# A change to a kernel

A Trainium2 kernel in Tile. Each change is traced through the code before it is run; then its result is given, and at the end why.

## The inputs

From the reference program:

~~~python
D_MODEL = 1024
BATCH = 1
SEQ = 512
DEPTH = 2
DEC_BATCH = 8
DEC_SEQ = 1
PAST_LEN = 1024
PAGE_SIZE = 128
RET_HEADS = 4
RET_DK = 64
RET_DV = 128
RET_CHUNK = 128
ATT_HEADS = 4
KV_HEADS = 2
HEAD_DIM = 64
WINDOW = 128
ATT_BLOCK = 128
CONV_CH = 256
CONV_K = 31
FFN_DIM = 2816
EPS = 1e-6
NEG_INF = -1e30
SPLITS = (RET_HEADS * RET_DK, RET_HEADS * RET_DK, RET_HEADS * RET_DV, RET_HEADS * RET_DV,
          ATT_HEADS * HEAD_DIM, KV_HEADS * HEAD_DIM, KV_HEADS * HEAD_DIM, 2 * CONV_CH)
IN_DIM = sum(SPLITS)
MIX_DIM = RET_HEADS * RET_DV + ATT_HEADS * HEAD_DIM + CONV_CH
kernel_name = 'hymba_style_retention_swa_conformer_step'
_drawn_inputs = setup_inputs
def setup_inputs(seed: int = 0) -> dict:
    key = jax.random.key(seed)
    ks = iter(jax.random.split(key, 32))
    f32 = jnp.float32
    def nrm(shape, scale):
        return jax.random.normal(next(ks), shape, f32) * scale
    def gain(shape):
        return 1.0 + nrm(shape, 0.1)
    swa_buf = min(WINDOW, PAST_LEN)
    return {
        'x_prompt': nrm((BATCH, SEQ, D_MODEL), 1.0),
        'x_sample': nrm((DEC_BATCH, DEC_SEQ, D_MODEL), 1.0),
        'state_ret': nrm((DEPTH, DEC_BATCH, RET_HEADS, RET_DK, RET_DV), 0.5),
        'cache_k_win': nrm((DEPTH, DEC_BATCH, swa_buf, KV_HEADS, HEAD_DIM), 1.0),
        'cache_v_win': nrm((DEPTH, DEC_BATCH, swa_buf, KV_HEADS, HEAD_DIM), 1.0),
        'state_conv': nrm((DEPTH, DEC_BATCH, CONV_K - 1, CONV_CH), 0.5),
        'ffn1_norm': gain((DEPTH, D_MODEL)),
        'ffn1_wg': nrm((DEPTH, D_MODEL, FFN_DIM), D_MODEL ** -0.5),
        'ffn1_wu': nrm((DEPTH, D_MODEL, FFN_DIM), D_MODEL ** -0.5),
        'ffn1_wd': nrm((DEPTH, FFN_DIM, D_MODEL), FFN_DIM ** -0.5),
        'mix_norm': gain((DEPTH, D_MODEL)),
        'w_in': nrm((DEPTH, D_MODEL, IN_DIM), D_MODEL ** -0.5),
        'ret_norm_g': gain((DEPTH, RET_HEADS, RET_DV)),
        'q_norm_g': gain((DEPTH, HEAD_DIM)),
        'k_norm_g': gain((DEPTH, HEAD_DIM)),
        'sinks': nrm((DEPTH, ATT_HEADS), 0.5),
        'conv_w': nrm((DEPTH, CONV_K, CONV_CH), CONV_K ** -0.5),
        'conv_b': nrm((DEPTH, CONV_CH), 0.02),
        'conv_ln_g': gain((DEPTH, CONV_CH)),
        'conv_ln_b': nrm((DEPTH, CONV_CH), 0.02),
        'conv_pw': nrm((DEPTH, CONV_CH, CONV_CH), CONV_CH ** -0.5),
        'w_out': nrm((DEPTH, MIX_DIM, D_MODEL), MIX_DIM ** -0.5),
        'ffn2_norm': gain((DEPTH, D_MODEL)),
        'ffn2_wg': nrm((DEPTH, D_MODEL, FFN_DIM), D_MODEL ** -0.5),
        'ffn2_wu': nrm((DEPTH, D_MODEL, FFN_DIM), D_MODEL ** -0.5),
        'ffn2_wd': nrm((DEPTH, FFN_DIM, D_MODEL), FFN_DIM ** -0.5),
    }
def setup_inputs(seed=0):
    import zlib
    import numpy as np
    out = dict(_drawn_inputs(seed))
    spreads = {}
    factors = {'q_norm_g': 3.873, 'sinks': 8.0, 'conv_b': 3.648, 'conv_ln_b': 7.222}
    for name, (base, spread) in spreads.items():
        noise = np.random.default_rng([zlib.crc32(name.encode()), seed]).standard_normal(out[name].shape)
        drawn = base * np.exp(spread * noise) if base else spread * noise
        out[name] = __import__('jax').numpy.asarray(drawn.astype(out[name].dtype))
    for name, factor in factors.items():
        out[name] = (out[name] * factor).astype(out[name].dtype)
    return out
~~~

## The kernel

This version passes the check below. Parts that the changes do not touch are left out, as marked.

~~~python
import math
from contextlib import ExitStack
import numpy as np
import concourse.bass as bass
import concourse.tile as tile
from concourse import mybir
from concourse._compat import with_exitstack
F32 = mybir.dt.float32
F32R = mybir.dt.float32r
AF = mybir.ActivationFunctionType
ALU = mybir.AluOpType
AX = mybir.AxisListType
DEPTH, D, SEQ, NB = 2, 1024, 512, 8
KD = D // 128
NT = SEQ + NB
HN = NT // 2
FFN = 2816
NF = FFN // 128
PAIRED = (5, 6, 7, 9, 10, 11, 13, 14, 15, 17, 18, 20, 21)
GROUPS = ((0, 8, True), (8, 16, True), (16, 22, False))
JP = 4
CK = 31
EPS = 1e-6
UNIT = 2 * NT
CT = 8
PC = JP * 128
PRODUCTS = ("a11", "s1", "s2", "a12", "s3", "s4", "a22")
LNEXP, SILU = "natural_log_exp_and_others", "silu_and_others"
P_OFF, P_COLS = {}, 0
for _n, _w in (
    ("ffn1_norm", KD), ("mix_norm", KD), ("ffn2_norm", KD), ("ret_g", 4), ("q_g", 1), ("k_g", 1),
    ("sinks", 4), ("sink32", 1), ("conv_w", 2 * CK), ("conv_b", 2), ("ln_g", 2), ("ln_b", 2),
):
    P_OFF[_n] = P_COLS
    P_COLS += _w
C_OFF, C_COLS = {}, 0
for _n, _w in (
    ("ident", 128), ("kdec", 4), ("cd", 2), ("gs", 2), ("bias", 1024), ("decT", 512), ("qdec", 256), ("bias32", 128),
    ("blk64", 128),
):
    C_OFF[_n] = C_COLS
    C_COLS += _w
C_MIX = C_OFF["bias"]
def shape_constants():
    c = np.zeros((128, C_COLS), np.float64)
    def put(name, a):
        a = np.asarray(a, np.float64)
        a = a.reshape(a.shape[0], -1)
        c[: a.shape[0], C_OFF[name] : C_OFF[name] + a.shape[1]] = a
    h = np.arange(4)
    lg = np.log1p(-np.exp2(-5.0 - h))
    slope = np.exp2(-2.0 * (h + 1.0))
    p = np.arange(128)
    put("ident", np.eye(128))
    j, i = p[:, None, None], p[None, None, :]
    put("decT", np.where(i >= j, 0.125 * np.exp(-lg[None, [0, 2, 1, 3], None] * (j + 1)), 0.0))
    head = 2 * np.arange(2)[None, :] + (p // 64)[:, None]
    put("qdec", np.exp(lg[head][:, :, None] * (i + 1)))
    put("kdec", 0.125 * np.exp(lg[None, :] * (127 - p[:, None])))
    put("cd", np.exp(lg[head] * 128))
    put("gs", np.exp(lg[head]))
    dist = p[:, None, None] + 128 - np.arange(256)[None, None, :]
    put("bias", np.where((dist >= 0) & (dist < 128), -slope[None, :, None] * dist, -1e30))
    r = np.arange(32)
    put("bias32", -slope[r // 8][:, None] * ((128 - p) % 128)[None, :])
    put("blk64", ((p // 64)[:, None] == (p // 64)[None, :]) / 64.0)
    return c.astype(np.float32)
ORDER = """
CG0 al nrm h nrm pw l nrm pw h nrm l nrm CG0 rd RK0 CG0 CA0 h RK0 l CA1 CA0 h CG0 t l t t t CG1 t h t l t t t t CA1 t
RV1 h CG1 t CG1 l t t t t RV2 h t t RV1 l t t t t RV3 t RV1 h t RV2 l t t t t t RK1 h l t RV3 RV2 t ts ts RV1 RK1 t h
l RV2 RV1 RK1 RK1 RV2 RQ0 RK1 CG1 t t t t RQ0 t t h t l t t t t RQ1 RV3 RV0 h RQ1 qr l t t t t t RG0 t h t RV0 l t t t
RG0 t t RV0 AQ0 h t RG0 l t t t t AQ1 h AQ0 l t t RV0 h RV3 AQ1 RV3 RV0 t ri2 t AQ1 rv ri0 rv AQ1 RK0 cv ri0 AQ0 AQ0
rl AK0 AQ1 cv ri2 AQ1 rs0 cv RK0 rs0 AQ1 l h rs1 AV0 l rs1 AK0 AK0 RG1 h AK0 AV0 l AV0 rm RG1 h RG1 l AQ0 rm rm cv AQ0
RG2 AQ0 cv qs cv RG3 h RG2 cv l RG2 cv h RG3 AV0 RG3 cv AV0 RK0 kv cv kv cv kv AK0 l AK0 ri2 AK0 AK0 ri0 ri2 s1 ri0 n0
n2 s1 n1 n0 n3 s0 n3 n2 s0 n0 n1 n0 s3 s1 g0 n2 s1 n1 n2 g0 s1 n1 g2 n3 g1 s1 g1 g0 n3 g3 s0 s1 sa s2 g2 s3 g1 g3 s3
s1 s1 g2 g3 s0 s0 s1 sa a0 s3 s3 s2 a1 sa a0 s2 sa a2 a1 h s2 s2 l s3 a2 a3 s3 sa s3 a3 h sa s0 l s3 sa s0 s3 s0 sa s0
s2 a4 s0 s2 a5 a4 a6 a5 sa h s2 a6 a7 s2 s2 b0 l h l b1 b0 b0 b1 b0 b0 b2 h b0 b1 b1 b2 b1 b2 b1 b2 b3 l b4 h b3 b3 l
b2 b3 b5 b4 b3 b2 b4 b3 b4 b6 h b5 b5 l b4 b5 b7 a7 b6 b5 b4 b5 b6 b6 b7 b6 b7 b6 b7 b7 b7
""".split()
START = "x0 h0 x1 s0 s1 h1 x2 x3 s2 h2 x4 s3 x5 s4 h3 x6 s5 x7 s6 s7 c2".split()
OUT = dict(a=("R0", "R1", "R2", "R3"), b=("A0", "A1", "C0", "C1"))
def ffn_steps():
    steps = [("hidden", f) for f in range(NF)]
    for n, g in reversed(list(enumerate(GROUPS))):
        steps.insert(min(g[1] + 1, NF), ("down", n))
    return steps
def ffn_tiles(first, gate, up):
    return [(o, k) for k in range(KD) for o in (gate, up)] if first else [(o, k) for o in (gate, up) for k in range(KD)]
def streams():
    w_in = [n for i, n in enumerate(ORDER) if len(n) == 3 and n[:2].isupper() and n not in ORDER[:i]]
    w_out = [(r, int(n[1])) for i, n in enumerate(ORDER) if n[0] in OUT and n[1:].isdigit() and n not in ORDER[:i] for r in OUT[n[0]]]
    return w_in, w_out
MIX_CHUNKS = (len(streams()[0]) * KD + len(streams()[1])) // CT
RAW = 4
@with_exitstack
def step_kernel(ctx: ExitStack, tc: tile.TileContext, io: dict):
    nc = tc.nc
    def pool(name, bufs, **kw):
        return ctx.enter_context(tc.tile_pool(name=name, bufs=bufs, **kw))
    const = pool("const", 1)
    wraw = pool("wraw", RAW)
    wspl = pool("wspl", 3)
    units = pool("units", 22)
    work = pool("work", 6)
    small = pool("small", 1)
    psum = pool("psum", 4, space=bass.MemoryType.PSUM)
    dram = pool("dram", 2, space=bass.MemoryType.DRAM)
    x = const.tile([128, KD, NT], F32, name="x")
    xh = const.tile([128, KD, NT], F32R, name="xh")
    xl = const.tile([128, KD, NT], F32R, name="xl")
    acc = const.tile([128, NT], F32, name="acc")
    R = const.tile([128, NT], F32, name="R")
    Rd = const.tile([128, 2, NT], F32, name="Rd")
    par = const.tile([128, DEPTH, P_COLS], F32, name="par")
    cc = const.tile([128, C_MIX], F32, name="cc")
    mixc = []
    epst = const.tile([128, 1], F32, name="epst")
    ones = {}
    def cst(name, *shape):
        n = int(np.prod(shape))
        c = C_OFF[name]
        if c < C_MIX:
            a = cc[:, c : c + n]
        else:
            c -= C_MIX
            a = mixc[c // 1024][:, c % 1024 : c % 1024 + n]
        if len(shape) == 2:
            a = a.rearrange("p (a b) -> p a b", a=shape[0])
        return a
    def prm(l, name, i=0, n=1):
        o = P_OFF[name] + i
        return par[:, l, o : o + n]
    ident = cst("ident", 128)
    def v2(t):
        return t.rearrange("p (a b) -> p a b", a=2)
    def unit(dt=F32):
        return units.tile([128, UNIT], dt, tag="m", name="m")
    def load_mix_constants():
        mixc[:] = [unit() for _ in range(2)]
        for t, a in zip(mixc, io["cm"]):
            nc.gpsimd.dma_start(t[:, :1024], a)
    def wt(name, n=NT, dt=F32, bufs=None):
        return work.tile([128, n], dt, tag="t", name=name)
    def ptile():
        return psum.tile([128, 2, 512], F32, tag="o", name="o")
    NCH = io["w"].shape[0]
    seq, slot = [], [0]
    def add_chunks(n):
        for _ in range(n):
            seq.append(("chunk", chunk[0]))
            slot.append(slot[-1] + 2)
            chunk[0] += 1
    def add_products(n):
        for _ in range(n):
            for name in PRODUCTS:
                seq.append((name, chunk[0]))
                slot.append(slot[-1] + 1)
            chunk[0] += 2
    chunk = [0]
    for _ in range(DEPTH):
        for part in range(3):
            if part == 1:
                add_chunks(MIX_CHUNKS)
                continue
            for step, n in ffn_steps():
                if step == "hidden" and n in PAIRED:
                    add_products(1)
                elif step == "hidden":
                    add_chunks(2 * KD // CT)
                elif GROUPS[n][2]:
                    add_products(KD // 2)
# ... lines 172 to 175 left out
    at, nxt, loaded, pending = [0, 0], [0], [0], []
    def load(dma=True):
        while loaded[0] < NCH and (loaded[0] < RAW or loaded[0] - RAW in done):
            i = loaded[0]
            loaded[0] += 1
            raw[i] = wraw.tile([128, CT * 128], F32, tag="w", name="w")
            if dma:
                nc.sync.dma_start(raw[i], io["w"][i])
    def sums(u):
# ... lines 185 to 191 left out
        (a21, a11), (a22, a12) = ((raw[j][:, :PC], raw[j][:, PC:]) for j in (i, i + 1))
        if name == "s1":
            nc.vector.tensor_add(Rd[:, 0, :PC], a21, a22)
        elif name == "s2":
            nc.vector.tensor_sub(a21, a21, a11)
            nc.vector.tensor_add(Rd[:, 1, :PC], a21, a22)
        elif name == "s4":
            nc.vector.tensor_sub(Rd[:, 0, :PC], a12, Rd[:, 1, :PC])
    def source(u):
        name, i = seq[u]
        if name == "chunk":
            return raw[i]
        if name[0] == "a":
            return dict(a11=raw[i][:, PC:], a12=raw[i + 1][:, PC:], a22=raw[i + 1][:, :PC])[name]
        return raw[i][:, :PC] if name == "s3" else Rd[:, int(name == "s2"), :PC]
    def parts_of(u):
        tag = ("wh", "wl")
        if seq[u][0] == "chunk":
            return tuple(wspl.tile([128, CT * 128], F32R, tag=t, name=t) for t in tag)
        t = tag[slot[u] % 2]
        w = wspl.tile([128, CT * 128], F32R, tag=t, name=t)
        return w[:, :PC], w[:, PC:]
    def split_hi():
        u = nxt[0]
        if u < len(seq):
            nxt[0] += 1
            load()
            sums(u)
            spl[u] = parts_of(u)
            nc.scalar.copy(spl[u][0], source(u))
            pending.append(u)
    def split_lo(n=9):
        for u in pending[:n]:
            h, lo = spl[u]
            nc.vector.tensor_sub(lo, source(u), h.bitcast(F32))
            name, i = seq[u]
            if name in ("chunk", "s3", "a22"):
                done.add(i + (name == "a22"))
                load()
        del pending[:n]
    def ahead(u):
        old = len(pending)
        while nxt[0] < len(seq) and slot[nxt[0] + 1] - slot[u] <= 6:
            split_hi()
        if seq[u][0] == "chunk":
            split_lo()
        else:
            split_lo(old)
            sums(nxt[0])
            sums(nxt[0] + 1)
    def next_tile(look=True):
        u, c = at
        if c == 0 and look:
            ahead(u)
        at[:] = (u, c + 1) if c + 1 < CT else (u + 1, 0)
        s = slice(c * 128, (c + 1) * 128)
        return spl[u][0][:, s], spl[u][1][:, s]
# ... lines 249 to 252 left out
        at[0] = u + 1
# ... lines 254 to 262 left out
    def mm3(o, w, vh, vl, first, last):
        for i, (a, b) in enumerate(((w[0], vl), (w[0], vh), (w[1], vh))):
            for s in range(2):
                nc.tensor.matmul(
                    o[:, s, :HN], lhsT=a, rhs=b[:, s * HN : (s + 1) * HN],
                    start=first and i == 0, stop=last and i == 2,
                )
    act = [None]
    def table(name):
        if act[0] != name:
            nc.scalar.preload_act_table_set(name)
            act[0] = name
    def split(h, lo, src):
        nc.scalar.copy(h, src)
        nc.vector.tensor_sub(lo, src, h.bitcast(F32))
    def colsum(o, w, parts):
        for i, v in enumerate(parts):
            for s in range(2):
                nc.tensor.matmul(
                    o[:, s, :HN], lhsT=w, rhs=v[:, s * HN : (s + 1) * HN],
                    start=i == 0, stop=i == len(parts) - 1,
                )
    def run(parts):
        for _ in parts:
            pass
    def rsqrt(out, o):
        m = o[:, :, :HN]
        y0, t = wt("y0"), wt("nt")
        table(LNEXP)
        nc.scalar.activation(v2(y0), m, AF.Ln, bias=epst)
        nc.scalar.activation(y0, y0, AF.Exp, scale=-0.5)
        nc.scalar.activation(t, y0, AF.Square, scale=math.sqrt(0.5))
        yield
        nc.vector.scalar_tensor_tensor(v2(t), m, epst[:, :1], v2(t), op0=ALU.add, op1=ALU.mult)
        nc.vector.scalar_tensor_tensor(out, t, 1.5, y0, op0=ALU.subtract, op1=ALU.mult, reverse0=True)
    def prep(l, gain, k):
# ... lines 299 to 304 left out
        yield
        s = acc if k == 0 else wt("sq")
        nc.scalar.activation(s, x[:, k], AF.Square)
        yield
# ... lines 309 to 311 left out
    def norm():
        ah, al = wt("ah", dt=F32R), wt("al", dt=F32R)
        nc.scalar.copy(ah, acc)
        yield
        nc.vector.tensor_sub(al, acc, ah.bitcast(F32))
        yield
        o = ptile()
        colsum(o, ones[1024], (ah, al))
        yield
        yield from rsqrt(R, o)
        yield
    waiting = []
    def advance():
        while waiting:
            try:
                next(waiting[0])
                return True
            except StopIteration:
                del waiting[0]
    def flush():
        while advance():
            pass
    def gated(t, u):
        table(SILU)
        nc.scalar.activation(t, t, AF.Silu)
        yield
        nc.vector.tensor_mul(u, u, t)
        yield
    def hidden(norm, first):
        og, ou = ptile(), ptile()
        for i, (o, k) in enumerate(ffn_tiles(first, og, ou)):
            mm3(o, next_tile(), xh[:, k], xl[:, k], k == 0, k == KD - 1)
            if i % 2:
                advance()
        if first:
            run(norm)
        t, u = wt("t"), wt("u")
        nc.vector.tensor_mul(v2(t), og[:, :, :HN], v2(R))
        nc.vector.tensor_mul(v2(u), ou[:, :, :HN], v2(R))
        return t, u
    def sums4(u, w):
        (b11, b12), (b21, b22) = ((z[:, :HN], z[:, HN:]) for z in (u, w))
        nc.vector.tensor_sub(b22, b12, b22)
        nc.vector.tensor_sub(b12, b12, b11)
        nc.vector.tensor_sub(b11, b11, b22)
        nc.vector.tensor_sub(b21, b21, b11)
        return u, w
    MEET = dict(a11=(0, 0), a12=(0, 1), s4=(0, 2), s2=(1, 0), s1=(1, 1), a22=(1, 2), s3=(1, 3))
    def meet(b, t):
        return {n: (b, t)[i][c] for n, (i, c) in MEET.items()}
    def halves(h, lo):
        return [tuple(z[:, i * HN : (i + 1) * HN] for z in (h, lo)) for i in range(4)]
    def sum_parts(th, tl, u, w):
        sums4(u, w)
        yield
        for i, src in enumerate((u, w)):
            nc.scalar.copy(th[:, i * NT : (i + 1) * NT], src)
        yield
        for i, src in enumerate((u, w)):
            c = slice(i * NT, (i + 1) * NT)
            nc.vector.tensor_sub(tl[:, c], src, th[:, c].bitcast(F32))
        yield
    def input_sums(l, name, j, xs):
        th, tl = unit(F32R), unit(F32R)
        e, o = 2 * j, 2 * j + 1
        b = [tuple(z[:, k, h * HN : (h + 1) * HN] for z in (xh, xl)) for k, h in ((e, 0), (o, 0), (o, 1))]
        xs.append(meet(b, halves(th, tl)))
        xg = wt("xg"), wt("xg")
        for t, k in zip(xg, (e, o)):
            nc.scalar.activation(t, x[:, k], AF.Copy, scale=prm(l, name, k))
        yield
        yield from sum_parts(th, tl, *xg)
# ... lines 384 to 397 left out
    def two_parts(u, hs):
        h = v2(unit(F32R))
        hs.append((h[:, 0], h[:, 1]))
        nc.scalar.copy(h[:, 0], u)
        yield
        nc.vector.tensor_sub(h[:, 1], u, h[:, 0].bitcast(F32))
        yield
    def seven(blocks, late, last, early=None):
# ... lines 406 to 409 left out
        advance()
        product("s1", m5, blocks, True)
        if early:
            early(m5)
        advance()
        product("s2", c22, blocks, False)
        nc.scalar.copy(c12, c22)
        advance()
        product("a12", c11, blocks, False)
        advance()
        product("s3", c22, blocks, False)
        nc.scalar.copy(c21, c22)
        advance()
# ... lines 423 to 428 left out
    def pair_down(m, blocks):
        def add(half, src, i=0, n=2):
            d = x[:, m + i : m + i + n, half * HN : (half + 1) * HN]
            nc.vector.scalar_tensor_tensor(d, src, 0.5, d, op0=ALU.mult, op1=ALU.add)
        def late(c12, c22, m5):
            add(1, c22.unsqueeze(1), 1, 1)
            add(1, c12.unsqueeze(1), 0, 1)
            add(1, m5.unsqueeze(1).to_broadcast([128, 2, HN]))
        seven(blocks, late, lambda one: add(0, one[:, :, :HN]))
    def pair_hidden(blocks):
        t, u, v = wt("t"), wt("u"), wt("v")[:, :HN]
        def late(c12, c22, m5):
            for d, c in ((t, c12), (u, c22)):
                nc.vector.tensor_add(d[:, HN:], c, v)
                nc.vector.tensor_mul(d[:, HN:], d[:, HN:], R[:, HN:])
        def last(one):
            for i, d in enumerate((t, u)):
                nc.vector.tensor_mul(d[:, :HN], one[:, i, :HN], R[:, :HN])
        seven(blocks, late, last, lambda m5: nc.scalar.copy(v, m5))
        return t, u
# ... lines 449 to 482 left out
    def mix(l, after):
        ret, att, conv = {}, {}, {}
        rk = small.tile([128, 20], F32, tag="rt", name="rt")
        rt, kdr = rk[:, :4], rk[:, 4:].rearrange("p (c h) -> p c h", c=4)
        su = small.tile([128, 80], F32, tag="su", name="su")
        vs, ks = su[:, :32].rearrange("p (h b) -> p h b", h=4), su[:, 32:48].rearrange("p (a b) -> p a b", a=2)
        qs = su[:, 48:80].rearrange("p (a b e) -> p a b e", a=2, e=2)
        nc.gpsimd.memset(qs, 0.0)
        pw = (const.tile([128, 512], F32R, tag="pwh", name="pwh"), const.tile([128, 512], F32R, tag="pwl", name="pwl"))
        pwr = wt("pwr")[:, :512]
        nc.sync.dma_start(pwr, io["pw"][l])
        def two(t):
            return t[:, :UNIT].rearrange("p (c t) -> p c t", c=2)
        def get(d, key, make):
            if key not in d:
                d[key] = make()
            return d[key]
        def in_tile():
            o = ptile()
            for k in range(KD):
                mm3(o, next_tile(False), xh[:, k], xl[:, k], k == 0, k == KD - 1)
            return o
        def turn(o, src, n=4):
            for c in range(n):
                nc.tensor.transpose(o[:, 0, c * 128 : (c + 1) * 128], src[:, c * 128 : (c + 1) * 128], ident)
        def pw_split():
            if l == 0:
                nc.vector.tensor_copy(ones[64], cst("blk64", 128))
            nc.scalar.copy(pw[0], pwr)
            yield
            nc.vector.tensor_sub(pw[1], pwr, pw[0].bitcast(F32))
            yield
        def decayed():
            for a in range(2):
                nc.vector.tensor_mul(
                    Rd[:, a, :SEQ].rearrange("p (c t) -> p c t", c=4), R[:, :SEQ].rearrange("p (c t) -> p c t", c=4),
                    cst("qdec", 2, 128)[:, a].unsqueeze(1).to_broadcast([128, 4, 128]),
                )
                nc.vector.tensor_copy(Rd[:, a, SEQ:], R[:, SEQ:])
            yield
        def token_scales():
            o = ptile()
            for c in range(4):
                nc.tensor.transpose(
                    o[:, 0, 32 * c : 32 * c + 32], R[:32, c * 128 : (c + 1) * 128], ident[:32, :32]
                )
            yield
            nc.vector.tensor_copy(rt, o[:, 0, :128].rearrange("p (c r) -> p c r", c=4)[:, :, 0])
            nc.vector.tensor_mul(
                kdr, rt.unsqueeze(2).to_broadcast([128, 4, 4]), cst("kdec", 4).unsqueeze(1).to_broadcast([128, 4, 4])
            )
            yield
        def conv_a(c):
            o = in_tile()
            yield
            if c == 0:
                conv["y"] = two(unit())
            u = unit()
            ub = u[:, : 30 + SEQ]
            flat = u[:, 30 + SEQ : 30 + SEQ + NB * CK]
            us = flat.rearrange("p (b t) -> p b t", b=NB)
            nc.gpsimd.memset(ub[:, :30], 0.0)
            nc.sync.dma_start(flat, io["s_conv"][l, c])
            a = wt("ca")
            nc.vector.scalar_tensor_tensor(v2(a), o[:, :, :HN], 0.5, v2(R), op0=ALU.mult, op1=ALU.mult)
            conv[c] = a, ub, us, flat
            yield
        def conv_g(c):
            o = in_tile()
            yield
            g = wt("cg")
            nc.vector.tensor_mul(v2(g), o[:, :, :HN], v2(R))
            yield
            table(SILU)
            nc.scalar.activation(g, g, AF.Tanh, scale=0.5)
            yield
            a, ub, us, flat = conv[c]
            nc.vector.scalar_tensor_tensor(ub[:, 30:], g[:, :SEQ], 1.0, a[:, :SEQ], op0=ALU.add, op1=ALU.mult)
            nc.vector.scalar_tensor_tensor(us[:, :, 30], g[:, SEQ:], 1.0, a[:, SEQ:], op0=ALU.add, op1=ALU.mult)
            nc.gpsimd.dma_start(io["o_convp"][l, c], ub[:, SEQ:])
            nc.gpsimd.dma_start(io["o_convs"][l, c], flat)
            yield
        def conv_taps():
            for c in range(2):
                y = conv["y"][:, c]
                ub, us = conv[c][1:3]
                bias = prm(l, "conv_b", c)
                for j in range(CK):
                    w = prm(l, "conv_w", c * CK + j)
                    if j == 0:
                        nc.vector.tensor_scalar(y[:, :SEQ], ub[:, :SEQ], w, bias, op0=ALU.mult, op1=ALU.add)
                    else:
                        nc.vector.scalar_tensor_tensor(
                            y[:, :SEQ], ub[:, j : j + SEQ], w, y[:, :SEQ], op0=ALU.mult, op1=ALU.add
                        )
                    yield
                t = wt("cs")[:, : NB * CK].rearrange("p (b t) -> p b t", b=NB)
                w = prm(l, "conv_w", c * CK, CK).unsqueeze(1).to_broadcast([128, NB, CK])
                nc.vector.tensor_mul(t, us, w)
                nc.vector.reduce_sum(y[:, SEQ:], t, axis=AX.X)
                nc.vector.tensor_scalar(y[:, SEQ:], y[:, SEQ:], bias, None, op0=ALU.add)
                yield
        def conv_rest():
            y = conv["y"]
            o = ptile()
            colsum(o, ones[256], [y[:, 0], y[:, 1]])
            yield
            yc = two(unit())
            for c in range(2):
                nc.vector.tensor_sub(v2(yc[:, c]), v2(y[:, c]), o[:, :, :HN])
            yield
            nc.scalar.activation(y, yc, AF.Square)
            yield
            o = ptile()
            colsum(o, ones[256], [y[:, 0], y[:, 1]])
            yield
            r = wt("lnr")
            yield from rsqrt(r, o)
            for c in range(2):
                nc.vector.tensor_mul(y[:, c], yc[:, c], r)
            yield
            hi, lo = two(unit(F32R)), two(unit(F32R))
            table(SILU)
            for c in range(2):
                nc.scalar.activation(
                    y[:, c], y[:, c], AF.Silu, scale=prm(l, "ln_g", c), bias=prm(l, "ln_b", c)
                )
                nc.scalar.copy(hi[:, c], y[:, c])
            yield
            for c in range(2):
                nc.vector.tensor_sub(lo[:, c], y[:, c], hi[:, c].bitcast(F32))
            yield
            os = []
            for m in range(2):
                o = ptile()
                os.append(o)
                for k in range(2):
                    s = slice(k * 256 + m * 128, k * 256 + m * 128 + 128)
                    mm3(o, (pw[0][:, s], pw[1][:, s]), hi[:, k], lo[:, k], k == 0, k == 1)
            yield
            hl = two(unit(F32R)), two(unit(F32R))
            for m, o in enumerate(os):
                nc.scalar.copy(v2(hl[0][:, m]), o[:, :, :HN])
            yield
            for m, o in enumerate(os):
                nc.vector.tensor_sub(v2(hl[1][:, m]), o[:, :, :HN], v2(hl[0][:, m]).bitcast(F32))
            conv["o"] = hl
            yield
        def att_load():
            for n in "kv":
                att[n + "flat"] = t = unit()[:, :1024]
                att[n + "new"] = t.rearrange("p (b j) -> p b j", b=NB)
                nc.sync.dma_start(t, io["c_" + n][l])
            m = att["m"] = unit()
            att["vtk"] = m[:, :512].rearrange("p (c d) -> p c d", c=4)
            nc.gpsimd.memset(m[:, 512:768], 0.0)
            yield
        def att_qk(g):
            o = in_tile()
            yield
            a = wt("az")
            nc.vector.tensor_mul(v2(a), o[:, :, :HN], v2(R))
            yield
            s, hl = wt("asq"), two(unit(F32R))
            nc.scalar.activation(s, a, AF.Square)
            nc.scalar.copy(hl[:, 0], s)
            yield
            nc.vector.tensor_sub(hl[:, 1], s, hl[:, 0].bitcast(F32))
            yield
            o = ptile()
            colsum(o, ones[64], (hl[:, 0], hl[:, 1]))
            yield
            r = wt("ar")
            yield from rsqrt(r, o)
            if g is not None:
                q = get(att, "q", lambda: two(unit()))[:, g]
                nc.vector.scalar_tensor_tensor(q, a, qg8[:, l : l + 1], r, op0=ALU.mult, op1=ALU.mult)
                yield
                return
            kT = att["k"] = unit()[:, :NT]
            nc.vector.scalar_tensor_tensor(kT, a, prm(l, "k_g"), r, op0=ALU.mult, op1=ALU.mult)
            yield
            nc.scalar.copy(att["knew"][:, :, 0], kT[:, SEQ:])
            nc.gpsimd.dma_start(io["o_kp"][l], kT[:, SEQ - 128 : SEQ])
            nc.gpsimd.dma_start(io["o_ks"][l], att["kflat"])
            yield
        def att_v():
            o = in_tile()
            yield
            av = unit()[:, :NT]
            nc.scalar.copy(v2(av), o[:, :, :HN])
            yield
            nc.vector.tensor_mul(av[:, SEQ:], av[:, SEQ:], R[:, SEQ:])
            yield
            o = ptile()
            turn(o, av)
            nc.tensor.transpose(o[:NB, 1, :128], av[:, SEQ:], ident)
            yield
            for c in range(4):
                nc.scalar.activation(
                    att["vtk"][:, c], o[:, 0, c * 128 : (c + 1) * 128], AF.Copy, scale=rt[:, c : c + 1]
                )
            nc.gpsimd.dma_start(io["o_vp"][l], att["vtk"][:, 3])
            vs = small.tile([NB, 128], F32, tag="vs", name="vs")
            nc.scalar.copy(vs, o[:NB, 1, :128])
# ... lines 688 to 690 left out
        def att_out():
            return get(att, "o", lambda: (two(unit(F32R)), two(unit(F32R))))
        def neg_max(out, scores, bias, nsink, ng):
            nc.vector.tensor_tensor_reduce(
                out, scores, bias, scale=-1.0, scalar=nsink, op0=ALU.add, op1=ALU.min, accum_out=ng
            )
        def att_prompt(n):
            nh = 1 if n == 0 else 2
            nk, c0 = 128 * nh, max(n - 1, 0)
            st = small.tile([128, 16], F32, tag=f"st{n % 2}", name="st")
            ng, den, es = (st[:, 4 * i : 4 * i + 4] for i in range(3))
            o = ptile()
            sc = o.rearrange("p a (b s) -> p (a b) s", b=2)
            for h in range(4):
                v, g = h // 2, h % 2
                s = slice(64 * v, 64 * v + 64)
                nc.tensor.matmul(
                    sc[:, h, :nk], lhsT=att["q"][s, g, n * 128 : (n + 1) * 128],
                    rhs=att["k"][s, c0 * 128 : c0 * 128 + nk], start=True, stop=True,
                )
            yield
            P = unit()[:, : 4 * nk].rearrange("p (h s) -> p h s", h=4)
# ... lines 713 to 737 left out
            PT = unit()
# ... lines 739 to 741 left out
            for g in range(2):
                for v in range(2):
                    for s in range(nh):
                        i = (2 * v + g) * nh + s
                        nc.tensor.matmul(
                            o[64 * v : 64 * v + 64, 0, g * 128 : (g + 1) * 128],
                            lhsT=att["vtk"][:, c0 + s, 64 * v : 64 * v + 64], rhs=PT[:, i * 128 : (i + 1) * 128],
                            start=s == 0, stop=s == nh - 1,
                        )
# ... lines 751 to 757 left out
        def att_sample_q():
            qsm = att["m"][:, 512:768]
            for h in range(4):
                v, g = h // 2, h % 2
                s = slice(64 * v, 64 * v + 64)
                nc.scalar.copy(qsm[s, h * 8 : h * 8 + 232 : 33], att["q"][s, g, SEQ:])
            yield
        def att_sample():
            st = small.tile([32, 4], F32, tag="st32", name="st32")
            ng, den, es = (st[:, i : i + 1] for i in range(3))
            p32 = small.tile([32, 128], F32, tag="p32", name="p32")
# ... lines 769 to 826 left out
        def ret_v(h):
            o = in_tile()
            yield
            vT = wt("vT")
            nc.scalar.copy(v2(vT), o[:, :, :HN])
            yield
            nc.vector.tensor_mul(vs[:, h], vT[:, SEQ:], R[:, SEQ:])
            yield
            o = ptile()
            turn(o, vT)
            yield
            vtk = get(
                ret, "vtk", lambda: [unit()[:, :1024].rearrange("p (c h v) -> p c h v", c=2, h=4) for _ in range(2)]
            )
            for c in range(4):
                nc.scalar.activation(
                    vtk[c // 2][:, c % 2, h], o[:, 0, c * 128 : (c + 1) * 128], AF.Copy, scale=rt[:, c : c + 1]
                )
            yield
        def ret_vs():
            o = ptile()
            nc.tensor.transpose(o[:32, 0, :128], vs.rearrange("p h b -> p (h b)"), ident)
            yield
            vst = small.tile([32, 128], F32, tag="p32", name="vst")
            nc.scalar.copy(vst, o[:32, 0, :128])
            sc = ret["sc"] = dram.tile([32, 128], F32, tag="sc", name="sc")
            nc.gpsimd.dma_start(sc, vst)
            yield
        def ret_load():
            ret["sflat"] = [unit()[:, :1024] for _ in range(2)]
            ret["s0"] = [t.rearrange("p (b v) -> p b v", b=NB) for t in ret["sflat"]]
            ret["vb"] = [unit()[:, :1024].rearrange("p (b v) -> p b v", b=NB) for _ in range(2)]
            for a in range(2):
                nc.sync.dma_start(ret["sflat"][a], io["s_ret"][l, a])
                for e in range(2):
                    h, s = 2 * a + e, slice(64 * e, 64 * e + 64)
                    nc.gpsimd.dma_start(
                        ret["vb"][a][s], ret["sc"][8 * h : 8 * h + 8].partition_broadcast(64)
                    )
            yield
        def ret_state(a):
            s0, vb = ret["s0"][a], ret["vb"][a]
            kb = ks[:, a].unsqueeze(2).to_broadcast([128, NB, 128])
            nc.vector.scalar_tensor_tensor(vb, vb, 0.125, kb, op0=ALU.mult, op1=ALU.mult)
            yield
            nc.vector.scalar_tensor_tensor(s0, s0, cst("gs", 2)[:, a : a + 1], vb, op0=ALU.mult, op1=ALU.add)
            nc.gpsimd.dma_start(io["o_rets"][l, a], ret["sflat"][a])
            yield
        def ret_kv():
            kv = [ptile() for _ in range(2)]
            for c in range(4):
                for h in range(4):
                    a, e = divmod(h, 2)
                    nc.tensor.matmul(
                        kv[c // 2][64 * e : 64 * e + 64, c % 2, a * 128 : (a + 1) * 128],
                        lhsT=ret["ktk"][:, c, 64 * h : 64 * h + 64], rhs=ret["vtk"][c // 2][:, c % 2, h],
                        start=True, stop=True,
                    )
            yield
            S = ret["S"] = unit()[:, :1024].rearrange("p (c a v) -> p c a v", c=4, a=2)
            nc.scalar.copy(S[:, 0], kv[0][:, 0, :256].rearrange("p (a v) -> p a v", a=2))
            yield
            for c in range(1, 4):
                for a in range(2):
                    nc.vector.scalar_tensor_tensor(
                        S[:, c, a], S[:, c - 1, a], cst("cd", 2)[:, a : a + 1],
                        kv[c // 2][:, c % 2, a * 128 : (a + 1) * 128], op0=ALU.mult, op1=ALU.add,
                    )
            for e in range(2):
                nc.gpsimd.dma_start(
                    io["o_retp"][l].rearrange("(a e) d v -> e d a v", e=2)[e], S[64 * e : 64 * e + 64, 3]
                )
            yield
        def ret_q(a):
            o = in_tile()
            yield
            q = get(ret, "q", lambda: two(unit()))[:, a]
            nc.vector.tensor_mul(v2(q), o[:, :, :HN], v2(Rd[:, a]))
            yield
        def ret_sample_q():
            for e in range(2):
                s = slice(64 * e, 64 * e + 64)
                nc.scalar.copy(qs[s, :, :, e], ret["q"][s, :, SEQ:])
            yield
        def ret_prompt(c0):
            o = ptile()
            sc = o.rearrange("p e (i a t) -> p e i a t", i=2, a=2)
            for i in range(2):
                t = slice((c0 + i) * 128, (c0 + i + 1) * 128)
                for h in range(4):
                    a, e = divmod(h, 2)
                    s = slice(64 * e, 64 * e + 64)
                    nc.tensor.matmul(
                        sc[:, e, i, a], lhsT=ret["kT"][s, a, t], rhs=ret["q"][s, a, t], start=True, stop=True
                    )
            yield
            au = unit()[:, :1024].rearrange("p (i e a t) -> p i e a t", i=2, e=2, a=2)
            for i in range(2):
                nc.vector.scalar_tensor_tensor(
                    au[:, i], sc[:, :, i], rt[:, c0 + i : c0 + i + 1],
                    cst("decT", 512).rearrange("p (e a t) -> p e a t", e=2, a=2), op0=ALU.mult, op1=ALU.mult,
                )
            yield
            o = ptile()
            oo = o.rearrange("p e (i a t) -> p e i a t", i=2, a=2)
            for i in range(2):
                c = c0 + i
                for a in range(2):
                    for e in range(2):
                        nc.tensor.matmul(
                            oo[:, e, i, a], lhsT=ret["vtk"][c // 2][:, c % 2, 2 * a + e], rhs=au[:, i, e, a],
                            start=i == 0 and a == 0, stop=c == 0, skip_group_check=True,
                        )
            for i in range(2):
                c = c0 + i
                t = slice(c * 128, (c + 1) * 128)
                for a in range(2):
                    for e in range(2):
                        s = slice(64 * e, 64 * e + 64)
                        if c:
                            nc.tensor.matmul(
                                oo[:, e, i, a], lhsT=ret["S"][s, c - 1, a], rhs=ret["q"][s, a, t],
                                start=False, stop=True, skip_group_check=True,
                            )
            yield
            for a in range(2):
                t = ret_o(a)[:, :, c0 * 128 : (c0 + 2) * 128]
                nc.scalar.copy(t.rearrange("p e (i t) -> p e i t", i=2), oo[:, :, :, a])
            yield
        def ret_o(a):
            return get(ret, ("oT", a), lambda: two(unit()))
        def ret_sample():
            o = ptile()
            for a in range(2):
                for b in range(NB):
                    i = a * 16 + 2 * b
                    nc.tensor.matmul(
                        o[:, 0, i : i + 2], lhsT=ret["s0"][a][:, b], rhs=qs[:, a, b], start=True, stop=True
                    )
                yield
            for a in range(2):
                nc.scalar.copy(
                    ret_o(a)[:, :, SEQ:], o[:, 0, 16 * a : 16 * a + 16].rearrange("p (b e) -> p e b", e=2)
                )
            yield
        def ret_norm(h):
            oT = ret_o(h // 2)[:, h % 2]
            s = wt("rsq")
            nc.scalar.activation(s, oT, AF.Square)
            yield
            o = ptile()
            colsum(o, ones[128], [s])
            yield
            r = wt("rr")
            yield from rsqrt(r, o)
            nc.vector.scalar_tensor_tensor(oT, oT, prm(l, "ret_g", h), r, op0=ALU.mult, op1=ALU.mult)
            yield
        def ret_gate(h):
            o = in_tile()
            yield
            sg = get(ret, ("g", h // 2), lambda: two(unit()))[:, h % 2]
            nc.vector.tensor_mul(v2(sg), o[:, :, :HN], v2(R))
            yield
            table(SILU)
            nc.scalar.activation(sg, sg, AF.Silu)
            yield
        def ret_out(h):
            sg, oT = ret["g", h // 2][:, h % 2], ret_o(h // 2)[:, h % 2]
            nc.vector.tensor_mul(sg, sg, oT)
            yield
            hi, lo = ret["hl", h] = xh[:, h], xl[:, h]
            nc.scalar.copy(hi, sg)
            yield
            nc.vector.tensor_sub(lo, sg, hi.bitcast(F32))
            yield
        def row_input(name):
            j = int(name[1])
            if name[0] == "R":
                return ret["hl", j]
            h_, l_ = (att if name[0] == "A" else conv)["o"]
            return h_[:, j], l_[:, j]
        def out(names, m, last):
            o = ptile()
            for i, n in enumerate(names):
                mm3(o, next_tile(False), *row_input(n), i == 0, i == len(names) - 1)
            yield
            nc.vector.tensor_add(v2(x[:, m]), v2(x[:, m]), o[:, :, :HN])
            yield
            if last:
                yield from after(m)
        def chunk_hi():
            while True:
                split_hi()
                yield
        def chunk_lo():
            while True:
                split_lo(1)
                yield
        steps = dict(
            h=chunk_hi(), l=chunk_lo(), nrm=norm(), pw=pw_split(), rd=decayed(), ts=token_scales(), t=conv_taps(),
            cv=conv_rest(), al=att_load(), AK0=att_qk(None), AV0=att_v(), qs=att_sample_q(), qr=ret_sample_q(), sa=att_sample(),
            rv=ret_vs(), rl=ret_load(), kv=ret_kv(), rm=ret_sample(), ri0=ret_prompt(0), ri2=ret_prompt(2),
        )
        for i in range(KD):
            steps.update({n + str(i): out(rows, i, n == max(OUT)) for n, rows in OUT.items()})
        for i in range(4):
            steps.update({
                f"RV{i}": ret_v(i), f"RG{i}": ret_gate(i), f"n{i}": ret_norm(i), f"g{i}": ret_out(i),
                f"s{i}": att_prompt(i),
            })
        for i in range(2):
            steps.update({
                f"CA{i}": conv_a(i), f"CG{i}": conv_g(i), f"AQ{i}": att_qk(i), f"RK{i}": ret_k(i),
                f"RQ{i}": ret_q(i), f"rs{i}": ret_state(i),
            })
        for name in ORDER:
            next(steps[name])
    ctx.enter_context(tc.manual_schedule())
    nc.vector.memset(epst, EPS)
    nc.scalar.dma_start(par, io["par"])
    load(False)
    spl[0], spl[1] = parts_of(0), parts_of(1)
    nxt[0] = 2
    done.update((0, 1))
    def load_x(a, b):
        nc.sync.dma_start(x[:, a:b], io["x"][a:b].rearrange("k p t -> p k t"))
    def half(f, i):
        s = slice(i % 2 * 512, i % 2 * 512 + 512)
        f(i // 2, s)
    def half_load(i, s):
        nc.sync.dma_start(raw[i][:, s], io["w"][i][:, s])
    def half_split(i, s):
        split(spl[i][0][:, s], spl[i][1][:, s], raw[i][:, s])
    load_x(0, 1)
    half(half_load, 0)
    load_x(1, 2)
    half(half_load, 1)
    load_x(2, 4)
    half(half_load, 2)
    load_x(4, 6)
    half(half_load, 3)
    load_x(6, 8)
    nc.sync.dma_start(raw[2], io["w"][2])
    nc.sync.dma_start(cc, io["cc"])
    nc.sync.dma_start(raw[3], io["w"][3])
    onef = wt("onef")[:, :128]
    nc.vector.memset(onef, 1.0 / 1024)
    ones[1024] = const.tile([128, 128], F32R, tag="one1024", name="one1024")
    nc.vector.tensor_copy(ones[1024], onef)
    ones[64] = const.tile([128, 128], F32R, tag="one64", name="one64")
    for n in (256, 128):
        ones[n] = const.tile([128, 128], F32, tag=f"one{n}", name=f"one{n}")
        nc.vector.memset(ones[n], 1.0 / n)
    nsink = const.tile([128, DEPTH, 5], F32, name="nsink")
    nc.vector.tensor_scalar(nsink, par[:, :, P_OFF["sinks"] : P_OFF["sinks"] + 5], -1.0, None, op0=ALU.mult)
    qg8 = const.tile([128, DEPTH], F32, name="qg8")
    for l in range(DEPTH):
        nc.vector.tensor_scalar(qg8[:, l : l + 1], prm(l, "q_g"), 0.125, None, op0=ALU.mult)
    table(LNEXP)
    parts = [prep(0, "ffn1_norm", k) for k in range(KD)]
    for step in START:
        if step[0] == "h":
            half(half_split, int(step[1]))
        elif step[0] == "c":
            split_hi()
            split_lo()
        elif step[0] == "x":
            next(parts[int(step[1])])
            next(parts[int(step[1])])
        else:
            run(parts[int(step[1])])
    first_norm = norm()
    next(first_norm)
    next(first_norm)
    def store(m):
        nc.sync.dma_start(io["y"][m], x[:, m])
        yield
    for l in range(DEPTH):
        ffn(l, "ffn1_norm", norm() if l else first_norm, lambda m: prep(l, "mix_norm", m))
        mix(l, lambda m: prep(l, "ffn2_norm", m))
        if l + 1 < DEPTH:
            ffn(l, "ffn2_norm", norm(), lambda m: prep(l + 1, "ffn1_norm", m))
        else:
            ffn(l, "ffn2_norm", norm(), store)
def host_arrays(i):
    f = {n: np.asarray(a) for n, a in i.items()}
    c = np.ascontiguousarray
    a = {}
    tok = np.concatenate([f["x_prompt"][0], f["x_sample"][:, 0]], axis=0)
    a["x"] = c(tok.T).reshape(KD, 128, NT)
    def cols(w):
        n, k, m = w.shape
        return w.reshape(n, k // 128, 128, m // 128, 128).transpose(0, 3, 2, 1, 4)
    gu = [np.stack([cols(f[f"ffn{j}_wg"]), cols(f[f"ffn{j}_wu"])], axis=2) for j in (1, 2)]
    for t in gu:
# ... lines 1122 to 1143 left out
    w = f["w_in"]
    rq, rk, rv, rg, aq, ak, av, ca, cg = np.split(w, [256, 512, 1024, 1536, 1792, 1920, 2048, 2304], axis=2)
    aq = aq.reshape(DEPTH, D, 2, 2, 64).transpose(0, 1, 3, 2, 4).reshape(DEPTH, D, 256)
    by = dict(RQ=rq, RK=rk, RV=rv, RG=rg, AQ=aq, AK=ak, AV=av, CA=ca, CG=cg)
    w = np.concatenate([by[n[:2]][:, :, int(n[2]) * 128 : int(n[2]) * 128 + 128] for n in w_in], axis=2)
    w_in = cols(w).reshape(DEPTH, -1, 128, 1024)
    w = f["w_out"]
    att = w[:, 512:768].reshape(DEPTH, 2, 2, 64, D).transpose(0, 2, 1, 3, 4).reshape(DEPTH, 256, D)
    row = {f"R{h}": w[:, h * 128 : h * 128 + 128] for h in range(4)}
    row.update({f"A{g}": att[:, g * 128 : g * 128 + 128] for g in range(2)})
    row.update({f"C{g}": w[:, 768 + g * 128 : 896 + g * 128] for g in range(2)})
    w_out = np.stack([row[r].reshape(DEPTH, 128, KD, 128)[:, :, m] for r, m in w_out], axis=1)
    w_out = w_out.reshape(DEPTH, -1, CT, 128, 128).transpose(0, 1, 3, 2, 4).reshape(DEPTH, -1, 128, 1024)
    a["w"] = np.concatenate([ffn[0], w_in, w_out, ffn[1]], axis=1).reshape(-1, 128, 1024)
    a["pw"] = c(f["conv_pw"].reshape(DEPTH, 2, 128, 256).transpose(0, 2, 1, 3)).reshape(DEPTH, 128, 512)
    def feat(v):
        return v.reshape(DEPTH, -1, 128).transpose(2, 0, 1)
    def rows(v, n):
        return np.broadcast_to(v[None], (128, DEPTH, n))
    sink32 = np.tile(np.repeat(f["sinks"], 8, axis=1), (1, 4)).T[:, :, None]
    par = dict(
        ffn1_norm=feat(f["ffn1_norm"]), mix_norm=feat(f["mix_norm"]), ffn2_norm=feat(f["ffn2_norm"]),
        ret_g=f["ret_norm_g"].transpose(2, 0, 1),
        q_g=np.tile(f["q_norm_g"], (1, 2)).T[:, :, None], k_g=np.tile(f["k_norm_g"], (1, 2)).T[:, :, None],
        sinks=rows(f["sinks"], 4), sink32=sink32,
        conv_w=f["conv_w"].reshape(DEPTH, CK, 2, 128).transpose(3, 0, 2, 1).reshape(128, DEPTH, 2 * CK),
        conv_b=feat(f["conv_b"]), ln_g=feat(f["conv_ln_g"]), ln_b=feat(f["conv_ln_b"]),
# ... lines 1171 to 1178 left out
    a["c_v"] = f["cache_v_win"].reshape(DEPTH, NB, 128, 128).transpose(0, 2, 1, 3).reshape(DEPTH, 128, 1024)
    return {n: c(v) for n, v in a.items()}
OUTS = dict(
    y=(KD, 128, NT), o_retp=(DEPTH, 4, 64, 128), o_rets=(DEPTH, 2, 128, 1024), o_kp=(DEPTH, 128, 128),
# ... lines 1183 to 1185 left out
def kernel(**inputs):
# ... lines 1187 to 1191 left out
    for n, a in arrays.items():
        io[n] = nc.dram_tensor(f"in_{n}", a.shape, mybir.dt.from_np(a.dtype), kind="ExternalInput").ap()
    for n, s in OUTS.items():
        io[n] = nc.dram_tensor(f"out_{n}", s, F32, kind="ExternalOutput").ap()
    with tile.TileContext(nc) as tc:
        step_kernel(tc, io)
    r = _run(nc, [{f"in_{n}": a for n, a in arrays.items()}], core_ids=[0])
    o = {n: np.asarray(r.results[0][f"out_{n}"]) for n in OUTS}
    y = o["y"].reshape(D, NT).T
# ... lines 1201 to 1217 left out
~~~

## The check

Each version is built for the chip and then run in the instruction-level simulator with its race detector on. The run must end, and the outputs must be finite and agree with the reference within bounds. A version can fail by a data race, a semaphore race, a deadlock, NaN or inf, wrong values, a read of memory that it has not written, or a refusal by the build. The simulator fills memory that was never written with NaN and refuses most reads of bytes that still belong to an earlier tile. Tile gives a tile its slot at its first write; tiles of one tag take their slots in the order in which the code first writes them, while other ready work may be reordered; a deadlock over slots is found when the kernel is built. The race detector takes semaphore waits and drains, with what follows from them, as order. Queue order serves between TensorE's matmuls and transposes, except in the row-tile case below; on another engine it does not order a compute instruction's write after an earlier compute instruction's read, whatever the distance. It also counts as data races, when nothing orders them, two engines on one PSUM bank and 32-partition quadrant, reads included; two matmuls from different row tiles of one tiling mode into one bank and quadrant; and two Pool instructions in which different Q7 cores both read or both write the same 16 partitions, the cores being counted from each operand's start partition. A wait on an engine's compute instruction covers its earlier compute instructions. Most reads of SBUF or PSUM bytes last written under another tensor's name are refused, padding included.

## Change 1, to the kernel above

~~~diff
--- before.py
+++ after.py
@@ -67,18 +67,19 @@
     return c.astype(np.float32)
 ORDER = """
 CG0 al nrm h nrm pw l nrm pw h nrm l nrm CG0 rd RK0 CG0 CA0 h RK0 l CA1 CA0 h CG0 t l t t t CG1 t h t l t t t t CA1 t
-RV1 h CG1 t CG1 l t t t t RV2 h t t RV1 l t t t t RV3 t RV1 h t RV2 l t t t t t RK1 h l t RV3 RV2 t ts ts RV1 RK1 t h
-l RV2 RV1 RK1 RK1 RV2 RQ0 RK1 CG1 t t t t RQ0 t t h t l t t t t RQ1 RV3 RV0 h RQ1 qr l t t t t t RG0 t h t RV0 l t t t
-RG0 t t RV0 AQ0 h t RG0 l t t t t AQ1 h AQ0 l t t RV0 h RV3 AQ1 RV3 RV0 t ri2 t AQ1 rv ri0 rv AQ1 RK0 cv ri0 AQ0 AQ0
-rl AK0 AQ1 cv ri2 AQ1 rs0 cv RK0 rs0 AQ1 l h rs1 AV0 l rs1 AK0 AK0 RG1 h AK0 AV0 l AV0 rm RG1 h RG1 l AQ0 rm rm cv AQ0
-RG2 AQ0 cv qs cv RG3 h RG2 cv l RG2 cv h RG3 AV0 RG3 cv AV0 RK0 kv cv kv cv kv AK0 l AK0 ri2 AK0 AK0 ri0 ri2 s1 ri0 n0
-n2 s1 n1 n0 n3 s0 n3 n2 s0 n0 n1 n0 s3 s1 g0 n2 s1 n1 n2 g0 s1 n1 g2 n3 g1 s1 g1 g0 n3 g3 s0 s1 sa s2 g2 s3 g1 g3 s3
-s1 s1 g2 g3 s0 s0 s1 sa a0 s3 s3 s2 a1 sa a0 s2 sa a2 a1 h s2 s2 l s3 a2 a3 s3 sa s3 a3 h sa s0 l s3 sa s0 s3 s0 sa s0
-s2 a4 s0 s2 a5 a4 a6 a5 sa h s2 a6 a7 s2 s2 b0 l h l b1 b0 b0 b1 b0 b0 b2 h b0 b1 b1 b2 b1 b2 b1 b2 b3 l b4 h b3 b3 l
-b2 b3 b5 b4 b3 b2 b4 b3 b4 b6 h b5 b5 l b4 b5 b7 a7 b6 b5 b4 b5 b6 b6 b7 b6 b7 b6 b7 b7 b7
+RV1 h CG1 t CG1 l t t t t RV2 h t t RV1 l t t t t RV3 t RV1 h t RV2 l t t t t t RK1 h l t RV3 RV2 t ts ts RV1 RK1 t h l
+RV2 RV1 RK1 RK1 RV2 RQ0 RK1 CG1 t t t t RQ0 t t h t l t t t t RQ1 RV3 RV0 h RQ1 qr l t t t t t RG0 t h t RV0 l t t t
+RG0 t t RV0 AQ0 h t RG0 l t t t t AQ1 h AQ0 l t t RV0 h RV3 AQ1 RV3 RV0 t ri2 t AQ1 rv ri0 rv AQ1 RK0 cv ri0 AQ0 AQ0 rl
+AK0 AQ1 cv ri2 AQ1 rs0 cv RK0 rs0 AQ1 l h rs1 AV0 l rs1 AK0 AK0 RG1 h AK0 AV0 l AV0 rm RG1 h RG1 l AQ0 rm rm cv AQ0 RG2
+AQ0 cv qs cv RG3 h RG2 cv l RG2 cv h RG3 AV0 RG3 cv AV0 RK0 kv cv kv cv kv AK0 l AK0 ri2 AK0 AK0 ri0 ri2 s1 c0 c0 ri0
+n0 n2 s1 n1 n0 n3 s0 n3 n2 s0 n0 n1 n0 s3 c1 c1 c2 c2 c3 c3 h c4 c4 l s1 g0 n2 s1 n1 n2 g0 s1 n1 g2 n3 g1 s1 g1 g0 n3
+g3 s0 s1 sa c5 c5 c6 c6 c7 c7 h s2 l g2 s3 g1 g3 s3 s1 s1 g2 g3 s0 s0 s1 sa a0 s3 s3 s2 a1 h sa a0 s2 l sa a2 a1 s2 s2
+s3 a2 a3 h s3 sa s3 l a3 sa s0 s3 sa s0 s3 s0 sa s0 s2 a4 s0 s2 a5 h a4 a6 a5 l sa s2 a6 a7 h s2 s2 b0 l b1 b0 b0 b1 b0
+b0 b2 b0 b1 b1 b2 b1 b2 b1 b2 b3 h b4 b3 b3 l b2 b3 b5 b4 b3 b2 b4 b3 b4 b6 b5 b5 b4 b5 b7 a7 b6 b5 b4 b5 b6 b6 b7 b6
+b7 b6 b7 b7 b7
 """.split()
 START = "x0 h0 x1 s0 s1 h1 x2 x3 s2 h2 x4 s3 x5 s4 h3 x6 s5 x7 s6 s7 c2".split()
-OUT = dict(a=("R0", "R1", "R2", "R3"), b=("A0", "A1", "C0", "C1"))
+OUT = dict(a=("R0", "R1", "R2", "R3"), b=("A0", "A1"), c=("C0", "C1"))
 def ffn_steps():
     steps = [("hidden", f) for f in range(NF)]
     for n, g in reversed(list(enumerate(GROUPS))):
@@ -584,17 +585,21 @@
                 yield
         def conv_rest():
             y = conv["y"]
-            o = ptile()
-            colsum(o, ones[256], [y[:, 0], y[:, 1]])
+            ys = wt("ys")
+            nc.vector.tensor_add(ys, y[:, 0], y[:, 1])
+            o = ptile()
+            colsum(o, ones[256], [ys])
             yield
             yc = two(unit())
             for c in range(2):
                 nc.vector.tensor_sub(v2(yc[:, c]), v2(y[:, c]), o[:, :, :HN])
             yield
             nc.scalar.activation(y, yc, AF.Square)
-            yield
-            o = ptile()
-            colsum(o, ones[256], [y[:, 0], y[:, 1]])
+            ys = wt("ys")
+            nc.vector.tensor_add(ys, y[:, 0], y[:, 1])
+            yield
+            o = ptile()
+            colsum(o, ones[256], [ys])
             yield
             r = wt("lnr")
             yield from rsqrt(r, o)
@@ -1028,7 +1033,7 @@
             rv=ret_vs(), rl=ret_load(), kv=ret_kv(), rm=ret_sample(), ri0=ret_prompt(0), ri2=ret_prompt(2),
         )
         for i in range(KD):
-            steps.update({n + str(i): out(rows, i, n == max(OUT)) for n, rows in OUT.items()})
+            steps.update({n + str(i): out(rows, i, n == "b") for n, rows in OUT.items()})
         for i in range(4):
             steps.update({
                 f"RV{i}": ret_v(i), f"RG{i}": ret_gate(i), f"n{i}": ret_norm(i), f"g{i}": ret_out(i),
~~~

### Trace

1. Hunks, in order.
 - `ORDER`: rewrapped; names `c0`..`c7` added, each twice; `h`/`l` positions moved in the tail. This moves PSUM tag "o" and weight chunks.
 - `OUT`: `b` loses C0, C1, which become group `c`. This sets the `w_out` stream order and `row_input`.
 - `conv_rest`: two `ys = wt("ys")` tiles (work tag "t", 6 slots), one `colsum` operand instead of two.
 - `steps.update`: the last flag becomes `n == "b"`.

2. Does the weight stream still match its consumers? `streams()` takes the first occurrences of names whose first letter is in `OUT` and whose rest is digits; `cv` fails `isdigit`. First occurrences run c0..c7, a0..a7, b0..b7. That is 16 + 32 + 16 = 64 tiles, or 8 chunks as before, so `MIX_CHUNKS` is unchanged. `out` draws all its tiles in its first step, so draw order is first-occurrence order, and the host builds `w_out` from the same list with `row[r]` for C0 and C1. Matched.

3. Are the chunks split in time? The old tail issued `h` after a1, a3 and so on, once per 8 tiles. The new tail issues `h` after c3 (8 tiles), c7 (16), a1 (24), a3 (32), a5 (40), a7 (48) and b3 (56). There are 7 `h` and 7 `l` in each tail, so the lead is the same.

4. Does any generator run past its end? A `c` generator has two yields and each name appears twice. b0 appears six times in both versions, with `yield from after(m)` kept for `b`. `cv` appears 11 times. `conv_rest` yields 11 times: four, then rsqrt's one, muls, silu, lo, products, hl0, hl1. The edits keep that number. `conv["o"]` is set at cv 11, just before the last `kv`, hence before c0. Closed.

5. Does `prep` overwrite `xh` too early? R rows live in `xh[:, h]`. The last read is a7's first step, which still precedes b0, and the b-step `prep` comes later. `c` reads only `conv["o"]` units. The adds into `x[:, m]` are all DVE work that Tile tracks. Values: the column sum of y0+y1 equals the two accumulated sums up to rounding, and `ones[256]` and `ys` are both F32. Closed.

6. Does `ys` fit the six "t" slots? The first `ys` is written and read inside cv1, where az of AQ0 and az of AQ1 are live. The second is written at cv3 and read at cv4. At cv3 the live tiles are az0, az1, and y0 and nt from AQ1's sixth step. AQ1's seventh step adds r, giving az0, az1, y0, nt, r, ys = 6. `ret_k` is left out, so whether RK0 holds a "t" tile there cannot be read. From the printed code it fits exactly. Later, AK0's third step has az0, az, asq and ys: 4.

7. PSUM tag "o": `pool("psum", 4)`, each tile two banks, so four live tiles fill all 8 banks. At c0 the live ones are ri0's `oo` (ri0's last step follows) and s1's `sc`. c0 makes three. Fits, and `c0 c0` releases it at once.

8. At c1 the order reads `n0 n2 s1 n1 n0 n3 s0 n3 n2 s0 n0 n1 n0 s3 c1 c1`. In `ret_norm`, step 1 squares, step 2 does `o = ptile()` and `colsum`, step 3 runs Ln on `m`, and step 4 reads `m` again in `scalar_tensor_tensor(v2(t), m, ...)`. The tile is therefore held from step 2 to step 4.
 - n0's second step: {n0}. s0's first step: {n0, s0}. n3's second: {n0, s0, n3}. n2's second: four.
 - s0's second step must release its `sc` (partly left out; otherwise the next line would already be a fifth in the passing order). n1's second: {n0, n3, n2, n1}, four.
 - n0's fourth releases one: {n3, n2, n1}. s3's first step takes `o = ptile()` for its scores: {n3, n2, n1, s3}, four.
 - c1's first step: `o = ptile()`, written by `mm3`. It is the fifth.

9. Can one of the four be free by then? n2's steps 3 and 4 stand after `c4 c4 l s1 g0`; n1's and n3's are later still; s3's second step comes after `g2`. None is released before c1 in code order. The old order put `s1 g0 n2 s1 n1 n2` at this place. By the printed steps, s3 took the fourth tile there and n2's fourth step gave one back.

10. Could the later work go ahead while c1 waits? c1's second step is a DVE `tensor_add` on its PSUM result. It precedes, on the Vector engine, n2's fourth step, whose `scalar_tensor_tensor` is what releases n2's tile. n1 and n3 release through the same DVE line. The Trainium skill's PSUM page states that the VectorE queue is strict FIFO. With instructions placed in code order the cycle is: c1's matmul needs a slot, the slot needs n2's DVE read, that read stands behind c1's add, and the add needs c1's matmul. s3's release also stands later in code, though its step 2 is partly left out.

11. What could open the cycle? A scheduler that moves the release of one of the four tiles ahead of c1. The kernel enters `tc.manual_schedule()`, and `ORDER` is written as an explicit interleave. Counts over other dense stretches test whether that order respects four:
 - cv9 makes RK0, AV0 and two `os` = 4 (taking RK0's step 4 as its transpose, partly unseen).
 - `kv` makes two `os` and two kv = 4.
 - AQ1's fifth step makes ri2, cv1, AK0 and AQ1 = 4.

 The old order reaches four repeatedly and, by these counts, never five. That fits code order being binding. What `manual_schedule` permits is not printed, so some doubt stays.

12. Remaining places. c2, c3 and c4 need the same missing slot right after c1. c5..c7 come after every n has finished, with only s and `sa` tiles about (partly left out). DVE and PE accesses to one bank are ordered by Tile's dependencies, so no race follows from the edit.

13. Weighing: stream order, step counts, values and work slots close. The fault that stands is the fifth "o" tile at c1 against four slots, with every release behind c1 on DVE in code order. A slot deadlock found at build is the forecast. The alternative is a pass, if ready work may overtake the waiting add.

Verdict before the run: it deadlocks (chance of passing: 30 in 100).

### Result

The version deadlocked.

~~~text
DeadlockException: Deadlock detected!
Tile w_6270 (needed by I-6271, InstDMACopy from kernel.py::184) is waiting for a slot of tag 'w' (without tag= or offset=, a tile's tag is its name) of pool 'wraw' (bufs=4); all of that tag's slots are held by w_5819, w_5838, w_5995, w_6087.
Tile wh_6252 (needed by I-6254, InstTensorCopy from kernel.py::222) is waiting for a slot of tag 'wh' (without tag= or offset=, a tile's tag is its name) of pool 'wspl' (bufs=3); all of that tag's slots are held by wh_5832, wh_5982, wh_6000.
Tile o_6210 (needed by I-6211, InstMatmult from kernel.py::267) is waiting for a slot of tag 'o' (without tag= or offset=, a tile's tag is its name) of pool 'psum' (bufs=4); all of that tag's slots are held by o_6180, o_6183, o_6198, o_6205.
If the tiles on a line above must be live at the same time, raise bufs= for their tag or give some of them another tag.
  line 1201, in kernel: with tile.TileContext(nc) as tc:
~~~

## Trying a fix

Steps 8 to 10 found it: `o_6210` is c1's output, the fifth tile of tag 'o'. Holders `o_6180`, `o_6183`, `o_6198` belong to n3, n2, n1, and `o_6205` to s3. The w and wh waits follow. A repair must run c1 to c4 before s3 takes the fourth slot.

~~~diff
--- before.py
+++ after.py
@@ -73,5 +73,5 @@
 AK0 AQ1 cv ri2 AQ1 rs0 cv RK0 rs0 AQ1 l h rs1 AV0 l rs1 AK0 AK0 RG1 h AK0 AV0 l AV0 rm RG1 h RG1 l AQ0 rm rm cv AQ0 RG2
 AQ0 cv qs cv RG3 h RG2 cv l RG2 cv h RG3 AV0 RG3 cv AV0 RK0 kv cv kv cv kv AK0 l AK0 ri2 AK0 AK0 ri0 ri2 s1 c0 c0 ri0
-n0 n2 s1 n1 n0 n3 s0 n3 n2 s0 n0 n1 n0 s3 c1 c1 c2 c2 c3 c3 h c4 c4 l s1 g0 n2 s1 n1 n2 g0 s1 n1 g2 n3 g1 s1 g1 g0 n3
+n0 n2 s1 n1 n0 n3 s0 n3 n2 s0 n0 n1 n0 c1 c1 c2 c2 c3 c3 h c4 c4 l s3 s1 g0 n2 s1 n1 n2 g0 s1 n1 g2 n3 g1 s1 g1 g0 n3
 g3 s0 s1 sa c5 c5 c6 c6 c7 c7 h s2 l g2 s3 g1 g3 s3 s1 s1 g2 g3 s0 s0 s1 sa a0 s3 s3 s2 a1 h sa a0 s2 l sa a2 a1 s2 s2
 s3 a2 a3 h s3 sa s3 l a3 sa s0 s3 sa s0 s3 s0 sa s0 s2 a4 s0 s2 a5 h a4 a6 a5 l sa s2 a6 a7 h s2 s2 b0 l b1 b0 b0 b1 b0
~~~

After n0's fourth step only n3, n2 and n1 hold tiles, so c1 takes the fourth slot; each second c step frees it, and s3 takes it after c4. Stream order and split positions stay. c5 to c7 stand just before s2's first tile, which found a free slot in the passing order, so they likely fit too. The left-out attention steps and effects hidden after this point remain the risk, a modest one. Chance of passing: 85 in 100.

The patched version passed the check.

The run confirms that drawing and releasing the tiles of `c1` to `c4` before `s3` fits four 'o' slots, and that `c5` to `c7` fit where they stand; the patched version was not run on a chip. The patch cures the fault. It keeps the group `c`, the stream order and the `h`/`l` marks, and gives up only starting `s3`'s scores ahead of `c1` to `c4`. The lines that release `s0`'s score tile are left out; the message bears the release out, as its four holders leave no place for that tile. The try's "must" is too strict: `c1` to `c4` could also have been placed after `n2`'s fourth step, which gives a slot back.

## Why change 1 failed

The rule is that a tile which finds all slots of its tag held, here the four of `pool("psum", 4)`, needs one release that does not itself wait for that tile, through a dependency or an engine's order. Each tile holds its slot from its first write to its last use. Here every release stands behind `c1`. It comes from Tile's slots being given at first write, with a later tile waiting for an earlier one's release.

Before the change, `s3` took the fourth slot. The names after it, `s1 g0 n2 s1 n1 n2`, likely asked for no fifth tile before `n2`'s fourth step gave one back.

On a chip. The build stops while the instructions are being ordered, so no program exists and nothing reaches a chip.

The trace in hindsight. Steps 8 to 10 decided it: the list {n3, n2, n1, s3}, then `c1` as the fifth. The ids agree with that count.

Step 3 is false: the old tail did not issue `h` "once per 8 tiles", and "the lead is the same" fails. With four tiles per `a` or `b` step, drawn at its first occurrence, its `h` marks stood at 12, 16, 28, 36, 44, 52 and 60 tiles. The new ones stand at 8, 16, 24, 32, 40, 48 and 56. The patched version keeps the new marks and passed.

Step 10 gave the Vector queue alone. The message adds a copy stuck at `wh_6252`, which stands before `n2`'s third step in code.

The doubt of step 11, whether ready work could overtake, is settled: it did not free a slot. `s0`'s release (step 8), `s3`'s (steps 9 and 10) and `RK0` (steps 6 and 11) rested on left-out lines.

To carry over. When steps are inserted into a hand-written interleave under `manual_schedule`, list the tiles of each tag alive at every insertion, from first write to last use in written order, and compare the count with bufs. Where the count is above bufs, ask whether any holder's release can run without the waiting tile; if none can, the build deadlocks.
